# A change to a kernel

A Trainium2 kernel in raw Bass. Each change is traced through the code before it is run; then its result is given, and at the end why.

## The inputs

From the reference program:

~~~python
D_MODEL = 1024
BATCH = 1
SEQ = 512
DEPTH = 1
CHUNK = 64
Q_BLOCK = 128
HEAD_DIM = 64
N_DIFF_HEADS = 4
N_SB_HEADS = 8
DIFF_WIDTH = N_DIFF_HEADS * 2 * HEAD_DIM
SB_WIDTH = N_SB_HEADS * HEAD_DIM
MIX_WIDTH = DIFF_WIDTH + SB_WIDTH
IN_WIDTH = 3 * MIX_WIDTH
D_FF = 4 * D_MODEL
ROPE_THETA = 10000.0
NORM_EPS = 1e-6
N_MOD = 6
DEPTH_2 = 2
N_MIXERS = 2
EXPAND = 2
D_INNER = EXPAND * D_MODEL
CONV_WIDTH = 31
CONV_IN_PROJ = 3 * D_INNER
RET_HEADS = 4
RET_QK_DIM = D_MODEL // RET_HEADS
RET_V_DIM = D_INNER // RET_HEADS
RET_IN_PROJ = 2 * RET_HEADS * RET_QK_DIM + 2 * D_INNER
CHUNK_2 = 128
ROPE_BASE = 10000.0
EPS = 1e-6
N_CONV_LAYERS = (DEPTH_2 + 1) // 2
N_RET_LAYERS = DEPTH_2 // 2
_first_inputs = second_inputs
_narrow_inputs = second_inputs
M_HEADS = 8
M_DQK = 64
M_DV = 128
M_QK = M_HEADS * M_DQK
M_V = M_HEADS * M_DV
M_CONV = 4
S_HEADDIM = 64
S_INNER = D_MODEL
S_HEADS = S_INNER // S_HEADDIM
S_GROUPS = 4
S_STATE = 128
S_CONV = 4
D_FF_3 = 2752
FFN_CONV = 3
def setup_inputs(seed=0):
    out = dict(first_inputs(seed))
    for name, value in second_inputs(seed + 1).items():
        if name != "x":
            out[name + "_2"] = value
    for name, value in third_inputs(seed + 2).items():
        if name != "x":
            out[name + "_3"] = value
    return out
def setup_inputs(seed=0):
    import zlib
    import numpy as np
    out = dict(_drawn_inputs(seed))
    spreads = {}
    factors = {'mix_norm_g': 3.235, 'lambda_q1': 5.858, 'lambda_k2': 8.0, 'diff_subln_g': 4.43}
    for name, (base, spread) in spreads.items():
        noise = np.random.default_rng([zlib.crc32(name.encode()), seed]).standard_normal(out[name].shape)
        drawn = base * np.exp(spread * noise) if base else spread * noise
        out[name] = __import__('jax').numpy.asarray(drawn.astype(out[name].dtype))
    for name, factor in factors.items():
        out[name] = (out[name] * factor).astype(out[name].dtype)
    return out
~~~

## The kernel

This version passes the check below. Parts that the changes do not touch are left out, as marked.

~~~python
import math
from contextlib import ExitStack, contextmanager
import concourse.bass as bass
import numpy as np
from concourse import mybir
F32 = mybir.dt.float32
F32R = mybir.dt.float32r
I32 = mybir.dt.int32
ALU = mybir.AluOpType
ACT = mybir.ActivationFunctionType
AX_X = mybir.AxisListType.X
ds = bass.ds
P = 128
S = 512
NB = S // P
D = 1024
KC = D // P
TW = 256
# ... lines 19 to 23 left out
CONV_K = 31
# ... lines 25 to 32 left out
EXP_AND_LOG = "natural_log_exp_and_others"
def constants():
# ... lines 35 to 44 left out
    sq = {
# ... lines 46 to 58 left out
    rope = np.stack([np.cos(ang.astype(np.float64)), np.sin(ang.astype(np.float64))], 1).astype(f)
# ... lines 60 to 70 left out
def _two_pi_parts():
    rest, parts = 2.0 * math.pi, []
    for _ in range(3):
# ... lines 74 to 82 left out
def col(st, name, c, rows=P):
# ... lines 84 to 86 left out
def sems(nc, ctx, prefix, names):
# ... lines 88 to 99 left out
        self.ctx, self.programs, self.inner = ctx, {}, []
# ... lines 101 to 111 left out
    ctx = ExitStack()
    met, = sems(nc, ctx, name, "met")
    part = Part(ctx)
# ... lines 115 to 122 left out
    part.follow = follow
    return part
def zeroing(steps, passed=None):
    part = Part(ExitStack())
    done = [s for step in steps if isinstance(step, Part) for s in SEMS_OF.get(id(step.ctx), [])]
    @part.sync
    def _(sp):
        if passed:
            sp.wait_ge(*passed)
        for s in done:
            sp.sem_clear(s)
# ... lines 134 to 141 left out
    for n, part in enumerate(parts):
        before = meeting(nc, f"{name}{n}")
        for engine in ("sync", "gpsimd"):
# ... lines 145 to 152 left out
        def _(sp):
            for s in FINISHED:
                sp.sem_clear(s)
        for part in parts:
# ... lines 157 to 160 left out
    for part in parts:
        for p in [part] + part.inner:
            p.ctx.close()
    FINISHED[:] = CURRENT
    CURRENT.clear()
# ... lines 166 to 176 stand in the diff
        nonlocal r
        n = vec.shape[0]
        st.col0[name] = r
        full = n // P
        at = 0
# ... lines 182 to 214 left out
    part, beside_weights, columns, lam_part = (Part(c) for c in (ctx, *(ExitStack() for _ in range(3))))
    part.c_act = c_act
    part.first_turned = turned, 1
    @part.sync
    def _(sp):
        sp.dma_start(xt, t["x"][0].rearrange("(b p) n -> p b n", p=P)).then_inc(x_in, 16)
    @part.scalar
    def _(act):
        act.dma_start(st.small[:, 8:8 + KC], t["c"][0].rearrange("(k p) -> p k", p=P)).then_inc(c_in, 16)
        act.dma_start(st.squares[:, 0:2, :].rearrange("p s n -> p (s n)"), t["squares"][:, 0:2 * P]).then_inc(squares_in, 16)
        act.wait_ge(cleared, 1)
        for dst, src in first_moves:
            act.dma_start(dst, src).then_inc(first_rows_in, 16)
# ... lines 228 to 233 stand in the diff
    def small_loads(sp):
        sp.dma_start(st.squares[:, 2:, :].rearrange("p s n -> p (s n)"), t["squares"][:, 2 * P:]).then_inc(others_in, 16)
        for n, name in enumerate(("lambda_q1", "lambda_k1", "lambda_q2", "lambda_k2")):
            sp.dma_start(lam[:, n, :], t[name].to_broadcast([P, 64])).then_inc(lam_in, 16)
    @beside_weights.scalar
    def _(act):
        for dst, src in other_moves:
            act.dma_start(dst, src).then_inc(rows_in, 16)
        act.dma_start(st.inv_freq[:, :], t["inv_freq"]).then_inc(heads_in, 16)
        for n, (name, h) in enumerate((("m_i_bias_3", M_HEADS), ("m_f_bias_3", M_HEADS),
                                       ("s_dt_bias_3", S_HEADS), ("s_a_log_3", S_HEADS))):
            act.dma_start(st.heads[0:h, n:n + 1], t[name].rearrange("a h -> h a")).then_inc(heads_in, 16)
        act.dma_start(st.skip_row[:, :], t["s_d_3"].to_broadcast([P, S_HEADS])).then_inc(heads_in, 16)
    @lam_part.scalar
    def _(act):
        act.wait_ge(lam_done, 1)
        act.activation(st.small[:, 2:4], st.small[:, 0:2], ACT.Exp).then_inc(lam_done, 1)
# ... lines 251 to 256 stand in the diff
        pe.wait_ge(x_in, 16)
        for c in range(KC):
            if c >= 4:
                pe.wait_ge(x_out, c - 3)
            for b in range(NB):
                mm = pe.transpose(st.PS[:, c % 4, b * P:(b + 1) * P], xt[:, b, c * P:(c + 1) * P], st.ident)
            mm.then_inc(xt_turned, 1)
        pe.wait_ge(first_rows_in, 16 * len(first_moves))
        pe.transpose(st.PS[:, 7, 0:P], rows[:, 0, :], st.ident).then_inc(turned, 1)
    @part.vector
    def _(dve):
        for e, c in st.eps.items():
            ins = dve.memset(c, e)
        ins.then_inc(params_out, 1)
    @columns.tensor
    def _(pe):
        pe.wait_ge(rows_in, 16 * len(other_moves))
        for s in range(1, 8):
            mm = pe.transpose(st.PS[:, 4 + (s - 1) // 4, (s - 1) % 4 * P:(s - 1) % 4 * P + used[s]],
                              rows[0:used[s], s, :], st.ident[0:used[s], 0:used[s]])
        mm.then_inc(turned, 1)
    @columns.scalar
    def _(act):
        act.wait_ge(turned, 2)
        act.activation(st.params[:, P:5 * P], st.PS[:, 4, :], ACT.Copy)
        act.activation(st.params[:, 5 * P:n_rows], st.PS[:, 5, 0:tail_rows], ACT.Copy).then_inc(params_out, 1)
    @columns.vector
    def _(dve):
        dve.wait_ge(heads_in, 16 * n_heads)
        skips = st.skip_row.rearrange("p (c h) -> p h c", h=2)
        for half in range(2):
            rows_of = slice(64 * half, 64 * half + 64)
            dve.tensor_copy(st.skip[rows_of, :], skips[rows_of, half, :])
    @lam_part.vector
    def _(dve):
        dve.wait_ge(others_in, 16)
        for k, name in enumerate(("ident", "causal_neg", "strict_neg")):
            dve.tensor_copy(st.round_sq[:, k, :], st.sq[name])
# ... lines 295 to 297 left out
        dve.drain()
        dve.tensor_reduce(st.small[:, 0:1], lam[:, 4, :], AX_X, ALU.add)
        dve.tensor_reduce(st.small[:, 1:2], lam[:, 5, :], AX_X, ALU.add).then_inc(lam_done, 1)
        dve.wait_ge(lam_done, 2)
        dve.tensor_tensor(st.small[:, 4:5], st.small[:, 3:4], st.small[:, 2:3], ALU.subtract)
# ... lines 303 to 394 stand in the diff
        dve.drain()
# ... lines 396 to 416 stand in the diff
    def sum_later(n0, n1):
        sums_of = Part(ExitStack())
        @sums_of.tensor
        def _(pe):
            pe.wait_ge(later_added, n1)
            for n in range(n0, n1):
                for b in range(2):
                    mm = pe.matmul(st.PS[:, 6, 2 * (first + n) + b:2 * (first + n) + b + 1],
                                   later_sums[:, n, b * P:(b + 1) * P], st.ones[:, 0:1], start=True, stop=True)
            mm.then_inc(later_summed, 1)
        return sums_of
    bounds = (0, 4, 8, 11, later)
    later_pe = [sum_later(n0, n1) for n0, n1 in zip(bounds, bounds[1:])]
    later_end = Part(ExitStack())
    @later_end.vector
# ... lines 432 to 440 stand in the diff
    landed = sems(nc, ctx, name, " ".join(f"landed{n}" for n in range(N)))
    added, summed = sems(nc, ctx, name, "added summed")
    SLOT = lambda n: st.spare[:, (4 * n + 8) % 16:(4 * n + 8) % 16 + 4, :].rearrange("p c (h n) -> p (c h) n", h=2)
    sums = st.A[:, 16:18, :].rearrange("p c (h n) -> p (c h) n", h=2)
    odd = st.extra[:, 0, 0:TW]
    silu_c = st.small[:, 8:8 + KC]
    column = lambda n, b: st.PS[:, 7, 2 * (first + n) + b:2 * (first + n) + b + 1]
    w = t["ada_w"][0].rearrange("(k p) n -> p k n", p=P)
    def load(sp):
        sp.wait_ge(*memory_free)
        for n in range(N):
            sp.dma_start(SLOT(n), w[:, :, ds((first + n) * TW, TW)]).then_inc(landed[n], 16)
    def add_up(dve, n):
        dve.wait_ge(landed[n], 16)
# ... lines 455 to 463 left out
        dve.drain().then_inc(added, 1)
    def sum_up(pe):
        pe.wait_ge(added, N)
# ... lines 467 to 470 left out
    part = Part(ctx)
    @part.vector
    def _(dve):
        dve.wait_ge(summed, 1)
        a, b = 5 * KC, 6 * KC
        dve.tensor_tensor(st.mod[:, a:b], st.PS[:, 7, a:b],
                          st.params[:, st.col0["ada_b"] + a:st.col0["ada_b"] + b], ALU.add)
        dve.drain()
    return part, load, add_up, sum_up
def norm_part(nc, st, name, src, width, eps, gain, shift=None, out=None, split=None, centre=False,
              silu=False, times=None, tmp=None, scratch=None, src_ready=None, banks=(4, 5), banks_free=None):
    ctx = ExitStack()
    n = len(src)
    squared, added, rstd_in, scaled = sems(nc, ctx, name, "squared added rstd scaled")
    total, centred = sems(nc, ctx, name, "total centred") if centre else [None, None]
    silued, timed = sems(nc, ctx, name, "silued timed") if silu else [None] * 2
    hi_in, lo_in = sems(nc, ctx, name, "hi lo") if split else [None, None]
    scratch = st.spare[:, 0:6, :] if scratch is None else scratch
    mean, rstd = (scratch[:, k, :] for k in (4, 5))
    NSQ = 4
    TOTAL, SUMSQ = (st.PS[:, k, :] for k in banks)
    sq = scratch[:, 0:NSQ, :]
    y = out or tmp or src
    shift_after = bool(shift and out and not silu)
    part = Part(ctx)
    part.out_ready = lambda c: (scaled, c + 1)
    part.ready = lambda k: (lo_in, k + 1)
# ... lines 498 to 510 left out
    def _(act):
# ... lines 512 to 524 left out
        def hi(c):
# ... lines 526 to 532 left out
        for c in range(n + LAG):
            if c < n and (silu or split or shift_after):
                act.wait_ge(scaled, c + 1)
                if silu:
                    act.activation(y[c], y[c], ACT.Silu, bias=shift[c]).then_inc(silued, 1)
# ... lines 538 to 543 left out
    def _(dve):
        dve.drain()
        if centre:
# ... lines 547 to 549 left out
            for c in range(n):
                dve.tensor_tensor(src[c], src[c], mean, ALU.subtract).then_inc(centred, 1)
        dve.wait_ge(rstd_in, 1)
        b_folded = shift and not silu and not out
        def lo(c):
            dve.wait_ge(hi_in, c + 1)
            dve.scalar_tensor_tensor(split[1][c], y[c], shift[c] if b_folded else 0.0,
                                     split[0][c].bitcast(F32), ALU.add, ALU.subtract).then_inc(lo_in, 1)
        MULT, LO = 2, (5 if times else 3)
        dve.drain()
        for c in range(n + LO):
            if c < n:
                dve.scalar_tensor_tensor(y[c], src[c], gain[c], rstd, ALU.mult, ALU.mult).then_inc(scaled, 1)
            if times and 0 <= c - MULT < n:
                dve.wait_ge(silued, c - MULT + 1)
                dve.tensor_tensor(y[c - MULT], y[c - MULT], times[c - MULT], ALU.mult).then_inc(timed, 1)
# ... lines 566 to 612 stand in the diff
        self.shift, self.inner = shift, inner
        self.ctx = ExitStack()
        (self.raw_hi, self.raw_lo, self.squared, self.added, self.total, self.rstd_in, self.made, self.hi_in,
         self.lo_in) = sems(
            nc, self.ctx, name, "raw_hi raw_lo squared added total rstd made hi lo")
        self.shift_total, self.last_total = (1, 2) if shift else (None, 1)
        self.first_made = KC + 1
        if inner:
            self.mixed, self.gained, self.rescaled = sems(nc, self.ctx, name, "mixed gained rescaled")
        A = st.A
# ... lines 623 to 626 left out
        self.sq = [[A[:, scratch + 2 + 2 * k + j, :] for j in range(2)] for k in range(n)]
        self.wide = A[:, scratch + 6, :]
        self.first = A[:, scratch + 7:scratch + 9, :]
        self.sums = [st.PS[:, 6 + k, :] for k in range(n)]
        self.rstd = st.PS[:, 6, :]
        self.scales = [1.0] if not inner else [None, 1.0]
        src_seg.after = self.after_tile
        self.part = Part(self.ctx)
# ... lines 635 to 644 left out
    def scalar(self, act):
        st, X = self.st, self.st.X
# ... lines 647 to 674 left out
        act.activation(self.rstd, self.acc[0], ACT.Exp, scale=-0.5).then_inc(self.rstd_in, 1)
# ... lines 676 to 702 left out
    def vector(self, dve):
        st, X = self.st, self.st.X
# ... lines 705 to 716 left out
        def low(c):
            dve.wait_ge(self.hi_in, c + 1)
            dve.scalar_tensor_tensor(self.split[1][c], st.PS[:, 4 + c % 2, :], self.shift[c] if self.shift else 0.0,
                                     self.split[0][c].bitcast(F32), ALU.add, ALU.subtract).then_inc(self.lo_in, 1)
# ... lines 721 to 746 left out
        st = self.st
# ... lines 748 to 763 left out
class CentredNorm:
    EARLY, HALF = 6, 2
    def __init__(self, nc, st, name, src_seg, eps, gain, bias, split=None, pre=None, scratch=None):
        self.st, self.src, self.gain, self.bias, self.split, self.pre = st, src_seg, gain, bias, split, pre
        self.eps = eps * pre[1] if pre else eps
        self.ctx = ExitStack()
# ... lines 770 to 777 left out
        scratch = st.spare if scratch is None else scratch
        spare = lambda k: scratch[:, k, :]
        bank = lambda k: st.PS[:, k, :]
        self.acc, self.rest, self.rest_sq = spare(0), spare(1), spare(2)
        self.sq = [spare(k) for k in ((3, 4, 5, 6, 12, 13, 14, 15) if pre else range(3, 11))]
        self.own = [spare(7), spare(9), spare(8), spare(9), spare(8), spare(9), spare(10), spare(11)]
        self.TOTAL, self.SUMSQ, self.REST = bank(4), bank(5), bank(7)
# ... lines 785 to 787 left out
        self.rstd = bank(7) if split else spare(11)
        src_seg.after = self.after_tile
        src_seg.within = self.within_tile
        self.sums_at, self.squares_at, self.squares_within = (5, None, 0) if pre else (3, 7, 3)
        self.at = (0, 0) if pre else (0, 1)
        self.part = Part(self.ctx)
# ... lines 794 to 802 left out
    def after_tile(self, dve, i, p):
        X = self.st.X
# ... lines 805 to 830 left out
        pe.matmul(self.SUMSQ, self.st.ones, self.sq[c], start=(c == 0 and not self.pre),
                  stop=(c == KC - 1)).then_inc(self.summed, 1)
    def tensor(self, pe):
        X, ones = self.st.X, self.st.ones
        within = self.squares_within if self.src.rows > 7 * P else 0
# ... lines 836 to 852 left out
        st, X = self.st, self.st.X
# ... lines 854 to 869 left out
        act.activation(self.pivot, self.TOTAL, ACT.Copy, scale=1.0 / (self.EARLY * P)).then_inc(self.pivot_in, 1)
# ... lines 871 to 882 left out
        act.activation(self.sq[0], self.square_mean, ACT.Ln, bias=st.eps_col(self.eps))
        act.drain()
        act.activation(self.rstd, self.sq[0], ACT.Exp, scale=-0.5).then_inc(self.rstd_in, 1)
# ... lines 886 to 897 left out
        X = self.st.X
# ... lines 899 to 903 left out
        X = self.st.X
# ... lines 905 to 921 left out
        def low(c):
            dve.wait_ge(self.hi_in, c + 1)
            dve.scalar_tensor_tensor(self.split[1][c], X[:, c, :], self.bias[c], self.split[0][c].bitcast(F32),
                                     ALU.add, ALU.subtract).then_inc(self.lo_in, 1)
# ... lines 926 to 939 left out
    ctx = ExitStack()
    made, hi_in, lo_in = sems(nc, ctx, name, "made hi lo")
    part = Part(ctx)
    part.ready = lambda k: (lo_in, k + 1)
    @part.scalar
    def _(act):
        act.wait_ge(made, 1)
        for c in range(len(src)):
            act.activation(hi[c], src[c], ACT.Copy).then_inc(hi_in, 1)
    @part.vector
    def _(dve):
        dve.drain().then_inc(made, 1)
        for c in range(len(src)):
            dve.wait_ge(hi_in, c + 1)
            dve.tensor_tensor(lo[c], src[c], hi[c].bitcast(F32), ALU.subtract).then_inc(lo_in, 1)
    return part
class Phase:
    def __init__(self, col0, act=None, dve=None, order=None, takes=None, more=None, act_more=None, halves=None):
        self.col0, self.act, self.dve, self.more, self.act_more = col0, act, dve, more, act_more
        self.halves = halves
# ... lines 960 to 963 left out
    def __init__(self, w, rhs, rounds, phases, stride=2 * TW, mode="features", row0=0, rows=D, width=TW, ready=None, pieces=None):
        self.w, self.rhs, self.rounds, self.phases, self.mode = w, rhs, rounds, phases, mode
        self.row0, self.rows, self.stride, self.width, self.ready = row0, rows, stride, width, ready
# ... lines 967 to 974 left out
        self.kept_busy = 0
# ... lines 976 to 986 left out
        at = [q for q, ph in enumerate(self.phases) if ph.dve]
        return i * len(at) + (self.post0 + at.index(p) + 1)
    def staged_at(self, i, p):
        at = [q for q, ph in enumerate(self.phases) if ph.stages]
        return i * len(at) + (self.stage0 + at.index(p) + 1)
    def made_at(self, i, p):
        at = [q for q, ph in enumerate(self.phases) if ph.halves]
# ... lines 994 to 1004 left out
def tiles(w, rhs, n, col0, act=None, dve=None, **more):
    order, halves = more.pop("order", None), more.pop("halves", None)
# ... lines 1007 to 1034 left out
    for _ in range(n):
        pe.matmul(bank[:, 0:P], st.ones, st.ident, start=True, stop=True)
def weights_sems(nc, name):
    ctx = ExitStack()
# ... lines 1039 to 1041 left out
    landed, freed = weight_sems[0:2], weight_sems[2:4]
    split_done, multiplied, staged, posted, taken, asked, made, rounded, pair_split, bank_done = weight_sems[4:]
# ... lines 1044 to 1066 left out
        before = sum((g.base + q) % 2 == slot for q in range(p))
# ... lines 1068 to 1080 left out
        slot = t % 2
# ... lines 1082 to 1086 left out
        hi, lo = g.rhs
# ... lines 1088 to 1098 left out
        slot, (i, p) = t % 2, divmod(j, len(g.phases))
# ... lines 1100 to 1112 left out
        slot = g.base % 2
        return [2 * s + b for s in (slot, 1 - slot) for b in range(2)]
    part = Part(ctx)
    part.inner = [g for g in steps if isinstance(g, Part)]
# ... lines 1117 to 1337 left out
def to_chunks(st, c0, func=ACT.Copy, scale=1.0, step=4):
# ... lines 1339 to 1353 left out
def add_to_x(st, gate=None, x_scale=1.0):
# ... lines 1355 to 1366 left out
def rope_parts(nc, st, t, tables_free, groups=((0, 4, 1), (5, 2, 6), (3, 7))):
    ctx = ExitStack()
    tables_in, rotated, by_sin, done = sems(nc, ctx, "rope", "tables_in rotated by_sin done")
    cos, sin = st.spare[:, 0, :], st.spare[:, 1, :]
    ORDER = [c for g in groups for c in g]
    BANK = (4, 5, 7, 4, 5, 7, 5, 7)
# ... lines 1373 to 1376 left out
    def _(sp):
        sp.wait_ge(*tables_free)
        sp.dma_start(st.spare[:, 0:2, :], t["rope"]).then_inc(tables_in, 16)
    def group(chunks_of):
        part = Part(ExitStack())
        @part.tensor
        def _(pe):
            for c in chunks_of:
                n = ORDER.index(c)
                if BANK[n] in BANK[:n]:
                    pe.wait_ge(by_sin, max(k for k in range(n) if BANK[k] == BANK[n]) + 1)
                pe.matmul(ROTATED(c), st.sq["rot"], st.A[:, c, :], start=True, stop=True).then_inc(rotated, 1)
# ... lines 1389 to 1401 left out
def attention_part(nc, st, rope_done, hi, lo):
    ctx = ExitStack()
    (scored, maxed, exped, weighted, turned, wt_copied, summed, squared, ss_in, rstd_in, head_out) = sems(
        nc, ctx, "diff", "scored maxed exped weighted turned wt_copied summed squared ss rstd head_out")
    z_in, logged, sp_in, joined, suffixed, a_in, pv_done, pair_out, opened, hi_in, lo_in = sems(
        nc, ctx, "stick", "z logged softplus joined suffixed a pv pair_out opened hi lo")
    later_of, first_of = (lambda h: 2 * h + 1), (lambda h: 2 * h + 2)
    DH, SH, scale = DIFF_W // P, 8, 64 ** -0.5
# ... lines 1410 to 1413 left out
    cols = lambda n: st.cols[:, 16 * (n % 2):16 * (n % 2) + 16]
    TURNED, D_OUT, S_OUT = st.PS[:, 5, :], st.PS[:, 6, :], st.PS[:, 7, :]
    SCORES = lambda m: st.PS[:, 3 + m, :]
    AREA = 1280
    START = (0, 512, 1024, 896)
    flat = lambda a: a.rearrange("p c n -> p (c n)")[:, 0:AREA]
    Z, L, SP, AW = flat(st.PS[:, 0:3, :]), flat(st.spare[:, 1:4, :]), flat(st.spare[:, 4:7, :]), flat(st.spare[:, 7:10, :])
    JOINED = st.spare[:, 10, 0:2 * P]
    first, later = (lambda a: a[:, 0:S]), (lambda a: a[:, S:AREA])
# ... lines 1423 to 1427 left out
    part = Part(ctx)
    part.ready = lambda k: (lo_in, SPLIT.index(k) + 1)
    part.all_split = lo_in, KC
    part.k_order = SPLIT
    part.first_head_done = head_out, 1
# ... lines 1433 to 1674 left out
        def low(c):
            dve.wait_ge(hi_in, SPLIT.index(c) + 1)
            dve.tensor_tensor(lo[c], RESULT[c], hi[c].bitcast(F32), ALU.subtract).then_inc(lo_in, 1)
# ... lines 1678 to 1707 left out
    ctx = ExitStack()
# ... lines 1709 to 1714 left out
    def _(sp):
        sp.wait_ge(*memory_free)
        sp.dma_start(posi, t["positions_2"].to_broadcast([P, S])).then_inc(pos_in, 16)
    @sines.scalar
    def _(act):
        act.wait_ge(angled, 1)
        act.activation(sin, ang, ACT.Sin)
        act.activation(half_sin, ang, ACT.Sin, scale=0.5).then_inc(sine, 1)
# ... lines 1723 to 1768 left out
    def _(sp):
        sp.wait_ge(*rotated)
        sp.dma_start(st.spare[:, 0:4, :], t["decay"]).then_inc(decay_in, 16)
# ... lines 1772 to 1855 left out
    def _(pe):
        pe.wait_ge(decayed, NB * RET_HEADS)
        pe.wait_ge(copied, NB * RET_HEADS)
    @release.scalar
    def _(act):
        act.wait_ge(normed, NB * RET_HEADS)
# ... lines 1862 to 1927 left out
def mlstm_part(nc, st, beside, next_beside):
# ... lines 1929 to 1937 left out
    SS, T, LN, R, FLOOR = (table(k) for k in range(5))
# ... lines 1939 to 2139 left out
    def _(dve):
        dve.wait_ge(turned, 1)
        dve.tensor_scalar(st.cols[:, 0:64], st.PS[:, 6, 0:64], -1.0, None, ALU.mult)
        dve.tensor_copy(st.cols[:, 64:128], st.PS[:, 6, 64:128])
        dve.tensor_copy(st.spare[:, 9, 64:192], st.PS[:, 6, 128:256])
        dve.drain().then_inc(cols_in, 1)
# ... lines 2146 to 2180 left out
    def _(pe):
        pe.wait_ge(*banks_free)
        for c in range(first, first + 4):
            pe.wait_ge(*x_ready(c))
            for b in range(NB):
                mm = pe.transpose(st.PS[:, 4 + c % 4, b * P:(b + 1) * P], st.A[:, 16 + c, b * P:(b + 1) * P], st.ident)
            mm.then_inc(turned, 1)
    @part.vector
    def _(dve):
        for c in range(first, first + 4):
            dve.wait_ge(turned, c - first + 1)
            dve.tensor_tensor(XT[:, :, c * P:(c + 1) * P].rearrange("p b (r n) -> p b r n", r=2),
                              st.PS[:, 4 + c % 4, :].rearrange("p (b r n) -> p b r n", b=NB, r=2),
                              dt[:, :, 2 * c:2 * c + 2].unsqueeze(3).to_broadcast([P, NB, 2, 64]),
                              ALU.mult).then_inc(scaled, 1)
# ... lines 2196 to 2249 left out
    def _(act):
        for b in range(NC):
            act.wait_ge(bt_in, b + 1)
            act.activation(BT[b], st.PS[:, 4 + b, :], ACT.Copy).then_inc(bt_kept, 1)
        act.wait_ge(end_in, 1)
        act.activation(st.spare[:, 9, 192:256], st.PS[:, 7, 0:64], ACT.Copy).then_inc(dec_in, 1)
# ... lines 2256 to 2259 left out
    def _(pool):
        pool.wait_ge(*x_done)
        for b in range(NC - 1):
            decayed_input(pool, b)
    @last_input.gpsimd
    def _(pool):
        pool.wait_ge(s_in, 1)
        decayed_input(pool, NC - 1)
    @kept_early.scalar
    def _(act):
        act.wait_ge(s_in, 1)
        act.activation(STATE[0], S_NEW, ACT.Copy).then_inc(state_in, 1)
        for g in range(2):
            act.wait_ge(cb_in, g + 1)
            act.activation(st.A[:, 24 + g, :], scores(g), ACT.Copy).then_inc(kept, 1)
# ... lines 2275 to 2423 left out
    def _(act):
        for c in range(8):
            act.wait_ge(*src_ready(c))
            act.activation(SQ(c), src[c], ACT.Square).then_inc(squared, 1)
    @part.tensor
    def _(pe):
        pe.wait_ge(squared, 8)
        for g in range(S_GROUPS):
            pe.matmul(st.PS[:, 4 + g, :], st.ones, SQ(2 * g), start=True, stop=False)
            pe.matmul(st.PS[:, 4 + g, :], st.ones, SQ(2 * g + 1), start=False, stop=True).then_inc(ss_in, 1)
# ... lines 2434 to 2665 left out
def conv_module_steps(nc, st, w, rhs, rescale):
# ... lines 2667 to 2677 left out
    BESIDE = len(PROD)
    LAST = 3
    DIAGONAL = range(BESIDE + 1, BESIDE + 9, 2)
# ... lines 2681 to 2807 left out
def conv_norm_parts(nc, st, name, src, eps, gain, shift, times, split, conv_in):
# ... lines 2809 to 2814 left out
    EARLY, BY_POOL, HALF, RING = 10, 10, 8, 5
# ... lines 2816 to 2818 left out
    TOTAL, SUMSQ, REST = st.PS[:, 0, :], st.PS[:, 1, :], st.PS[:, 2, :]
# ... lines 2820 to 2854 left out
    def _(act):
# ... lines 2856 to 2875 left out
        def hi(c):
# ... lines 2877 to 2894 left out
    def low(dve, c):
        dve.wait_ge(hi_in, c + 1)
        dve.scalar_tensor_tensor(split[1][c], src[c], 0.0, split[0][c].bitcast(F32), ALU.add,
                                 ALU.subtract).then_inc(lo_in, 1)
# ... lines 2899 to 2956 left out
def gated_ffn_steps(nc, st, t, H, B, last_B, first_ready):
# ... lines 2958 to 2963 left out
    def pair(g, j0, rounds, width, ready, F, join=False):
# ... lines 2965 to 3008 left out
        c0 = g * D + j0 * P
# ... lines 3010 to 3018 left out
    opening = Part(ExitStack())
# ... lines 3020 to 3042 left out
def program(nc, t, out):
# ... lines 3044 to 3049 left out
    with ctx:
# ... lines 3051 to 3069 left out
        mod = sb("mod", [P, 64])
# ... lines 3071 to 3088 left out
        X = chunks(st.X, 0, KC)
        H, B = (st.Hh, st.Hl), (st.Bh, st.Bl)
        halves = lambda pair: (chunks(pair[0], 0, KC), chunks(pair[1], 0, KC))
        both = (chunks(st.Hh, 0, 8) + chunks(st.Bh, 0, 8), chunks(st.Hl, 0, 8) + chunks(st.Bl, 0, 8))
        pcols = lambda name, n, first=0: [col(st, name, first + c) for c in range(n)]
        mcols = lambda k: [st.mod[:, 8 * k + c:8 * k + c + 1] for c in range(KC)]
        gcols = lambda k: [st.gain[:, 8 * k + c:8 * k + c + 1] for c in range(KC)]
# ... lines 3096 to 3105 stand in the diff
            dv = wide_tiles(w_in, H, 1, 1024, to_tokens(tokens(8, 4)))
            sq = tiles(w_in, H, 2, 1536, act=to_chunks(st, 12, scale=0.125))
            sk = tiles(w_in, H, 2, 2048, act=to_chunks(st, 16))
            sv = wide_tiles(w_in, H, 1, 2560, to_tokens(tokens(20, 4)))
# ... lines 3110 to 3124 stand in the diff
            @part.vector
            def _(dve):
                vector_halves(st, dve, st.mod[:, 24:32])
                a, b = (st.col0[name] for name in ("final_norm_g", "conv_norm_2"))
                dve.tensor_tensor(st.gain_3_4[:, 0:KC], st.params[:, a:a + KC], st.params[:, b:b + KC], ALU.mult)
                dve.tensor_scalar(st.gain_3_4[:, KC:2 * KC], st.params[:, a:a + KC], D ** -0.5, None, ALU.mult)
# ... lines 3131 to 3133 left out
        def second_steps(attention, done):
# ... lines 3135 to 3183 left out
            tables, sines, turn, rotated = rotary_parts(
# ... lines 3185 to 3206 left out
        def third_steps():
# ... lines 3208 to 3212 left out
            def to_parts(e, acc, i, p):
# ... lines 3214 to 3216 left out
                hi = st.Bh[:, ds(i * 4 + 2 * p, 2), :]
# ... lines 3218 to 3247 left out
        def fourth_steps():
# ... lines 3249 to 3273 left out
                def _(act):
                    for j, x in enumerate(waiting):
                        act.activation(st.A[:, 2 * j:2 * j + 2, :], x, ACT.Sigmoid)
                    act.drain()
# ... lines 3278 to 3288 left out
            turn, front, kept_early, last_input, mamba = mamba_parts(
# ... lines 3290 to 3309 left out
                def _(act):
                    for b in range(2):
                        act.activation(held_z[b], held_z[b], ACT.Silu).then_inc(activated, 1)
                @part.vector
                def _(dve):
                    for b in range(2):
                        dve.wait_ge(activated, b + 1)
                        y = st.A[:, 16 + b, :]
                        dve.tensor_tensor(y, y, held_z[b], ALU.mult).then_inc(times, 1)
# ... lines 3319 to 3359 left out
~~~

## The check

Each version is built for the chip and then run in the instruction-level simulator with its race detector on. The run must end, and the outputs must be finite and agree with the reference within bounds. A version can fail by a data race, a semaphore race, a deadlock, NaN or inf, wrong values, a read of memory that it has not written, or a refusal by the build. The simulator fills memory that was never written with NaN and refuses most reads of bytes that still belong to an earlier tile. The race detector takes semaphore waits and drains, with what follows from them, as order. Queue order serves between TensorE's matmuls and transposes, except in the row-tile case below; on another engine it does not order a compute instruction's write after an earlier compute instruction's read, whatever the distance. It also counts as data races, when nothing orders them, two engines on one PSUM bank and 32-partition quadrant, reads included; two matmuls from different row tiles of one tiling mode into one bank and quadrant; and two Pool instructions in which different Q7 cores both read or both write the same 16 partitions, the cores being counted from each operand's start partition. A wait on an engine's compute instruction covers its earlier compute instructions. Most reads of SBUF or PSUM bytes last written under another tensor's name are refused, padding included.

## Change 1, to the kernel above

~~~diff
--- before.py
+++ after.py
@@ -166,11 +166,13 @@
 def load_parts(nc, st, t):
     ctx = ExitStack()
     (cleared, lam_in, heads_in, rows_in, x_in, turned, params_out, xt_turned, x_out,
-     lam_done, c_in, c_act, squares_in, first_rows_in, others_in) = sems(
+     lam_done, c_in, c_act, squares_in, first_rows_in, others_in, rstd_in, scaled) = sems(
         nc, ctx, "ld", "cleared lam_in heads_in rows_in x_in turned params_out xt_turned x_out lam_done c_in c_act "
-                 "squares_in first_rows_in others_in")
+                 "squares_in first_rows_in others_in rstd scaled")
     rows = st.A[:, 22:24, :].rearrange("p c (s n) -> p (c s) n", s=4)
     xt = st.A[:, 2:10, :].rearrange("p (b c) n -> p b (c n)", b=NB)
+    xr = st.A[:, 10:18, :].rearrange("p (b c) n -> p b (c n)", b=NB)
+    squares_of, logs, rstd = (st.cols[:, n * NB:(n + 1) * NB] for n in range(3))
     lam = st.extra[:, 1, :].rearrange("p (v n) -> p v n", n=64)
     moves, r, st.col0 = [], 0, {}
     def place(name, vec):
@@ -228,6 +230,15 @@
         silu_c = st.small[:, 8:8 + KC]
         act.wait_ge(c_in, 16)
         act.activation(silu_c, silu_c, ACT.Silu).then_inc(c_act, 1)
+        act.wait_ge(x_in, 16)
+        for b in range(NB):
+            act.activation(xr[:, b, :], xt[:, b, :], ACT.Square, accum_out=squares_of[:, b:b + 1])
+        act.preload_act_table_set(EXP_AND_LOG)
+        act.drain()
+        act.wait_ge(params_out, 1)
+        act.activation(logs, squares_of, ACT.Ln, bias=st.eps_col(1e-6), scale=1.0 / D)
+        act.drain()
+        act.activation(rstd, logs, ACT.Exp, scale=-0.5).then_inc(rstd_in, 1)
         for c in range(KC):
             act.wait_ge(xt_turned, c + 1)
             act.activation(st.X[:, c, :], st.PS[:, c % 4, :], ACT.Copy).then_inc(x_out, 1)
@@ -251,6 +262,9 @@
     @part.gpsimd
     def _(pool):
         pool.memset(rows.rearrange("p s n -> p (s n)"), 0.0).then_inc(cleared, 1)
+        pool.wait_ge(rstd_in, 1)
+        for b in range(NB):
+            pool.tensor_scalar(xr[:, b, :], xt[:, b, :], rstd[:, b:b + 1], 1.0, ALU.mult, ALU.mult).then_inc(scaled, 1)
     @part.tensor
     def _(pe):
         pe.wait_ge(squares_in, 16)
@@ -303,92 +317,126 @@
         dve.drain()
         dve.tensor_scalar(st.neg_lam, st.small[:, 4:5], -LAMBDA_INIT, None, ALU.add)
         dve.tensor_scalar(st.subln, col(st, "diff_subln_g", 0), 1.0 - LAMBDA_INIT, None, ALU.mult)
-    part.eps_in = params_out, 1
+    part.rows = xr
+    part.rows_in = scaled, NB
     return part, small_loads, beside_weights, columns, lam_part
-def modulation_parts(nc, st, t, c_act, first_turned, norm_sum):
+def opening_parts(nc, st, t, load, hi, lo, scratch):
     ctx = ExitStack()
-    SLOT = lambda s: st.raw_slot(s) if s < 2 else LATER_SLOT(s - 2)
-    LATER_SLOT = lambda s: st.spare[:, 4 * s:4 * s + 4, :].rearrange("p c (h n) -> p (c h) n", h=2)
-    N, BY_PE = 4, (2, 5)
+    N, ROUNDS, PAIRS = 4, 2, 4
+    SLOT = lambda s: st.spare[:, 4 * s:4 * s + 4, :].rearrange("p c (h n) -> p (c h) n", h=2)
+    ORDER = [n for p in range(PAIRS) for n in (p, PAIRS + p)]
+    BY_PE, BY_BOTH, HALF = (1, 2), 7, KC // 2
+    by_dve = [0, 4, 5, 6, 3, 7]
+    assert sorted([*by_dve, *BY_PE]) == sorted(ORDER)
     landed = sems(nc, ctx, "ada", " ".join(f"landed{s}" for s in range(N)))
     free = sems(nc, ctx, "ada", " ".join(f"free{s}" for s in range(N)))
-    asked, added, by_pe, later_added, later_summed = sems(
-        nc, ctx, "ada", "asked added by_pe later_added later_summed")
+    asked, added, pair_summed, gain_in, copied, later_added, later_summed = sems(
+        nc, ctx, "ada", "asked added pair_summed gain copied later_added later_summed")
+    turned, y_in, hi_in, lo_in = sems(nc, ctx, "n1", "turned y hi lo")
     first = 2 * D // TW
     later = 5 * D // TW - first
-    rounds, by_dve = first // N, [n for n in range(first) if n not in BY_PE]
     silu_c = st.small[:, 8:8 + KC]
     sums = st.A[:, 24:24 + len(by_dve), :].rearrange("p c (h n) -> p (c h) n", h=2)
     later_sums = st.A[:, 24:32, :].rearrange("p c (h n) -> p (c h) n", h=2)
     odd_sum = st.extra[:, 0, 0:TW]
+    BANK = lambda n, b: 6 if (n, b) == (BY_BOTH, 1) else 6 + n % PAIRS % 2
+    column = lambda n, b: st.PS[:, BANK(n, b), 2 * n + b:2 * n + b + 1]
+    TURNED = lambda c: st.PS[:, 4 + c % 2, :]
+    y = lambda c: scratch[:, c % 4, :]
+    DVE_FROM = KC - 2
+    gain, shift = st.gain, st.mod
     w = t["ada_w"][0].rearrange("(k p) n -> p k n", p=P)
-    part, credits, rest, later_v = (Part(c) for c in (ctx, *(ExitStack() for _ in range(3))))
+    part, credits, later_v = (Part(c) for c in (ctx, *(ExitStack() for _ in range(2))))
     assert later % N == 0
-    def load(sp, slot, s, turn, c0):
+    def fetch(sp, s, turn, c0):
         sp.wait_ge(free[s], turn + 1)
         sp.sem_inc(asked, 1)
-        sp.dma_start(slot, w[:, :, ds(c0, TW)]).then_inc(landed[s], 16)
+        sp.dma_start(SLOT(s), w[:, :, ds(c0, TW)]).then_inc(landed[s], 16)
+    def fetch_first(sp, j):
+        fetch(sp, j % N, j // N, ORDER[j] * TW)
+    def load_later(sp, n):
+        fetch(sp, n % N, n // N + ROUNDS, (first + n) * TW)
+    def wait_landed(e, n):
+        j = ORDER.index(n)
+        e.wait_ge(landed[j % N], 16 * (j // N) + 16)
+        return j % N
     @part.sync
     def _(sp):
-        for n in range(first):
-            load(sp, SLOT(n % N), n % N, n // N, n * TW)
-        sp.wait_ge(free[0], rounds + 1)
-    def second_slot_free(sp):
-        sp.wait_ge(free[1], rounds + 1)
-    def load_later(sp, n):
-        if n < 2:
-            sp.wait_ge(free[2 + n], rounds + 1)
-        load(sp, LATER_SLOT(n % N), n % N, n // N + rounds, (first + n) * TW)
+        for j in range(2):
+            fetch_first(sp, j)
     @credits.gpsimd
     def _(pool):
         for s in range(N):
             pool.nop().then_inc(free[s], 1)
+    def turn_rows(pe, c):
+        if c >= 2:
+            pe.wait_ge(hi_in, c - 1)
+            if c - 2 >= DVE_FROM:
+                pe.wait_ge(y_in, c - 1 - DVE_FROM)
+        for b in range(NB):
+            mm = pe.transpose(TURNED(c)[:, b * P:(b + 1) * P], load.rows[:, b, c * P:(c + 1) * P], st.ident)
+        mm.then_inc(turned, 1)
+    def add_up(pe, n):
+        pe.wait_ge(added, by_dve.index(n) + 1)
+        for b in range(2):
+            for odd in range(2):
+                mm = pe.matmul(column(n, b), sums[:, 2 * by_dve.index(n) + odd, b * P:(b + 1) * P], st.ones[:, 0:1],
+                               start=(odd == 0 and n != BY_BOTH), stop=(odd == 1))
+                if n == BY_BOTH and b == 0 and odd == 0:
+                    mm.then_inc(free[ORDER.index(n) % N], 1)
+        return mm
+    def products(pe, n, ks):
+        s = wait_landed(pe, n)
+        for b in range(2):
+            for k in ks:
+                mm = pe.matmul(column(n, b), SLOT(s)[:, k, b * P:(b + 1) * P], silu_c[:, k:k + 1],
+                               start=(k == ks[0]), stop=(k == KC - 1 and len(ks) == KC))
+        return mm, free[s]
+    def whole(pe, n):
+        mm, freed = products(pe, n, range(KC))
+        mm.then_inc(freed, 1)
     @part.tensor
     def _(pe):
-        column = lambda n, b: st.PS[:, 6, 2 * n + b:2 * n + b + 1]
-        def add_up(k):
-            pe.wait_ge(added, k + 1)
-            for b in range(2):
-                for odd in range(2):
-                    mm = pe.matmul(column(by_dve[k], b), sums[:, 2 * k + odd, b * P:(b + 1) * P],
-                                   st.ones[:, 0:1], start=(odd == 0), stop=(odd == 1))
-            return mm
-        def whole(n):
-            pe.wait_ge(landed[n % N], 16 * (n // N) + 16)
-            for b in range(2):
-                for k in range(KC):
-                    mm = pe.matmul(column(n, b), SLOT(n % N)[:, k, b * P:(b + 1) * P], silu_c[:, k:k + 1],
-                                   start=(k == 0), stop=(k == KC - 1))
-            mm.then_inc(free[n % N], 1)
-        pe.wait_ge(c_act, 1)
-        whole(BY_PE[0])
-        for c in range(KC // 2):
-            norm_sum(pe, c)
-        add_up(0)
-        for c in range(KC // 2, KC):
-            norm_sum(pe, c)
-        add_up(1)
-        whole(BY_PE[1])
-        for k in range(2, len(by_dve)):
-            mm = add_up(k)
-        mm.then_inc(by_pe, 1)
-    def accumulate(dve, tile, even, odd):
-        for k in range(KC):
+        pe.wait_ge(load.c_act, 1)
+        add_up(pe, 0)
+        add_up(pe, 4).then_inc(pair_summed, 1)
+        pe.wait_ge(*load.rows_in)
+        turn_rows(pe, 0)
+        turn_rows(pe, 1)
+        pe.wait_ge(copied, 1)
+        whole(pe, 1)
+    def among_chunks(pe, k):
+        if k == 2:
+            turn_rows(pe, 2)
+            turn_rows(pe, 3)
+            add_up(pe, 5).then_inc(pair_summed, 1)
+            whole(pe, 2)
+            add_up(pe, 6).then_inc(pair_summed, 1)
+        elif k == 4:
+            turn_rows(pe, 4)
+            turn_rows(pe, 5)
+            add_up(pe, 3)
+            pe.wait_ge(gain_in, PAIRS - 1)
+            products(pe, BY_BOTH, range(HALF, KC))
+        elif k == 6:
+            add_up(pe, BY_BOTH).then_inc(pair_summed, 1)
+            turn_rows(pe, 6)
+            turn_rows(pe, 7)
+    def accumulate(dve, tile, even, odd, ks=range(KC)):
+        for k in ks:
             a = odd if k % 2 else even
             if k < 2:
                 dve.tensor_scalar(a, tile[:, k, :], silu_c[:, k:k + 1], None, ALU.mult)
             else:
                 dve.scalar_tensor_tensor(a, tile[:, k, :], silu_c[:, k:k + 1], a, ALU.mult, ALU.add)
-            if k % 2 and k < KC - 1:
+            if k % 2 and k < ks[-1]:
                 dve.drain()
-    @part.vector
-    def _(dve):
-        dve.wait_ge(c_act, 1)
-        for k, n in enumerate(by_dve):
-            dve.wait_ge(landed[n % N], 16 * (n // N) + 16)
-            accumulate(dve, SLOT(n % N), sums[:, 2 * k, :], sums[:, 2 * k + 1, :])
-            dve.drain().then_inc(added, 1)
-            dve.sem_inc(free[n % N], 1)
+    def add_tile(dve, n):
+        s, at = wait_landed(dve, n), 2 * by_dve.index(n)
+        accumulate(dve, SLOT(s), sums[:, at, :], sums[:, at + 1, :], range(HALF if n == BY_BOTH else KC))
+        dve.drain().then_inc(added, 1)
+        if n != BY_BOTH:
+            dve.sem_inc(free[s], 1)
     def bias_and_gain(dve, a, b, norm, name):
         dve.tensor_tensor(st.mod[:, a:b], st.PS[:, 6, a:b],
                           st.params[:, st.col0["ada_b"] + a:st.col0["ada_b"] + b], ALU.add)
@@ -396,21 +444,73 @@
         g = st.params[:, st.col0[name]:st.col0[name] + KC]
         dve.scalar_tensor_tensor(st.gain[:, norm * KC:(norm + 1) * KC],
                                  st.mod[:, 24 * norm + 8:24 * norm + 16], 1.0, g, ALU.add, ALU.mult)
-    @rest.vector
+    def pair_of_columns(dve, p):
+        two = lambda a, at: a[:, at:at + 2 * KC].rearrange("p (s c) -> p s c", s=2)[:, :, 2 * p:2 * p + 2]
+        at = st.col0["ada_b"]
+        dve.wait_ge(pair_summed, p + 1)
+        if PAIRS + p == BY_BOTH:
+            for n, b in ((p, 0), (p, 1), (BY_BOTH, 0), (BY_BOTH, 1)):
+                c = 2 * n + b
+                dve.tensor_tensor(st.mod[:, c:c + 1], column(n, b), st.params[:, at + c:at + c + 1], ALU.add)
+        else:
+            dve.tensor_tensor(two(st.mod, 0), two(st.PS[:, 6 + p % 2, :], 0), two(st.params, at), ALU.add)
+        dve.drain()
+        g = st.params[:, st.col0["mix_norm_g"] + 2 * p:st.col0["mix_norm_g"] + 2 * p + 2]
+        dve.scalar_tensor_tensor(st.gain[:, 2 * p:2 * p + 2], st.mod[:, KC + 2 * p:KC + 2 * p + 2], 1.0, g,
+                                 ALU.add, ALU.mult)
+        dve.drain().then_inc(gain_in, 1)
+    def low(dve, c):
+        dve.wait_ge(hi_in, c + 1)
+        dve.tensor_tensor(lo[c], y(c), hi[c].bitcast(F32), ALU.subtract).then_inc(lo_in, 1)
+    @part.vector
     def _(dve):
-        dve.wait_ge(*first_turned)
+        dve.wait_ge(load.c_act, 1)
+        add_tile(dve, 0)
+        add_tile(dve, 4)
+        dve.wait_ge(*load.first_turned)
         dve.tensor_copy(st.params[:, 0:P], st.PS[:, 7, 0:P])
-        dve.wait_ge(by_pe, 1)
-        dve.drain()
-        bias_and_gain(dve, 0, 2 * KC, 0, "mix_norm_g")
+        dve.drain().then_inc(copied, 1)
+        pair_of_columns(dve, 0)
+        low(dve, 0)
+        low(dve, 1)
+        add_tile(dve, 5)
+        pair_of_columns(dve, 1)
+        add_tile(dve, 6)
+        low(dve, 2)
+        low(dve, 3)
+        pair_of_columns(dve, 2)
+        add_tile(dve, 3)
+        add_tile(dve, 7)
+        low(dve, 4)
+        low(dve, 5)
+        pair_of_columns(dve, 3)
+        for c in range(DVE_FROM, KC):
+            dve.wait_ge(turned, c + 1)
+            dve.tensor_scalar(y(c), TURNED(c), gain[:, c:c + 1], shift[:, c:c + 1], ALU.mult, ALU.add).then_inc(y_in, 1)
+        dve.drain()
+        for c in range(DVE_FROM, KC):
+            low(dve, c)
+    @part.scalar
+    def _(act):
+        for c in range(KC):
+            act.wait_ge(gain_in, c // 2 + 1)
+            act.wait_ge(turned, c + 1)
+            if c < DVE_FROM:
+                if c >= 4:
+                    act.wait_ge(lo_in, c - 3)
+                act.activation(y(c), TURNED(c), ACT.Identity, bias=shift[:, c:c + 1], scale=gain[:, c:c + 1])
+            else:
+                act.wait_ge(y_in, c - DVE_FROM + 1)
+            act.activation(hi[c], TURNED(c), ACT.Identity, bias=shift[:, c:c + 1],
+                           scale=gain[:, c:c + 1]).then_inc(hi_in, 1)
     @later_v.vector
     def _(dve):
         dve.drain()
         with dve.Fori(0, later // N) as i:
             for s in range(N):
-                dve.wait_ge(landed[s], i * 16 + 16 * (rounds + 1))
+                dve.wait_ge(landed[s], i * 16 + 16 * (ROUNDS + 1))
                 even = later_sums[:, ds(i * N + s, 1), :]
-                accumulate(dve, LATER_SLOT(s)[:, :, :], even.rearrange("p a n -> p (a n)"), odd_sum)
+                accumulate(dve, SLOT(s), even.rearrange("p a n -> p (a n)"), odd_sum)
                 dve.drain().then_inc(free[s], 1)
                 dve.tensor_tensor(even.rearrange("p a n -> p (a n)"), even.rearrange("p a n -> p (a n)"), odd_sum, ALU.add)
                 dve.drain().then_inc(later_added, 1)
@@ -432,9 +532,9 @@
     def _(dve):
         dve.wait_ge(later_summed, len(later_pe))
         bias_and_gain(dve, 2 * KC, 5 * KC, 1, "ffn_norm_g")
-    part.second_slot_free = second_slot_free
-    first_slot_read = free[0], rounds + 1 + later // N
-    return credits, part, rest, load_later, later_v, later_pe, later_end, first_slot_read
+    first_slot_read = free[0], ROUNDS + 1 + later // N
+    return (credits, part, fetch_first, among_chunks, lambda k: (lo_in, k + 1), load_later, later_v, later_pe, later_end,
+            first_slot_read)
 def last_modulation_parts(nc, st, t, name, memory_free):
     ctx = ExitStack()
     N, first = D // TW, 5 * D // TW
@@ -566,47 +666,6 @@
             if split and c >= LO:
                 lo(c - LO)
     return part
-def first_norm_parts(nc, st, src, eps, gain, shift, hi, lo, scratch, eps_in):
-    ctx = ExitStack()
-    squared, added, rstd_in, scaled, hi_in, lo_in = sems(nc, ctx, "n1", "squared added rstd scaled hi lo")
-    sums, apply = Part(ctx), Part(ExitStack())
-    SUMSQ, rstd = st.PS[:, 5, :], st.PS[:, 5, :]
-    y = [st.PS[:, 4, :], st.PS[:, 7, :]]
-    def norm_sum(pe, c):
-        pe.wait_ge(squared, c + 1)
-        pe.matmul(SUMSQ, st.ones, scratch[:, c % 4, :], start=(c == 0), stop=(c == KC - 1)).then_inc(added, 1)
-    @sums.scalar
-    def _(act):
-        act.drain()
-        for c in range(KC):
-            if c >= 4:
-                act.wait_ge(added, c - 3)
-            act.activation(scratch[:, c % 4, :], src[c], ACT.Square).then_inc(squared, 1)
-        act.wait_ge(added, KC)
-        act.wait_ge(*eps_in)
-        act.activation(scratch[:, 0, :], SUMSQ, ACT.Ln, bias=st.eps_col(eps), scale=1.0 / D)
-        act.drain()
-        act.activation(rstd, scratch[:, 0, :], ACT.Exp, scale=-0.5).then_inc(rstd_in, 1)
-    @apply.scalar
-    def _(act):
-        for c in range(KC):
-            act.wait_ge(scaled, c + 1)
-            act.activation(hi[c], y[c % 2], ACT.Identity, bias=shift[c]).then_inc(hi_in, 1)
-    @apply.vector
-    def _(dve):
-        def low(c):
-            dve.wait_ge(hi_in, c + 1)
-            dve.scalar_tensor_tensor(lo[c], y[c % 2], shift[c], hi[c].bitcast(F32),
-                                     ALU.add, ALU.subtract).then_inc(lo_in, 1)
-        dve.wait_ge(rstd_in, 1)
-        dve.drain()
-        for c in range(KC + 2):
-            if c >= 2:
-                low(c - 2)
-                dve.drain()
-            if c < KC:
-                dve.scalar_tensor_tensor(y[c % 2], src[c], gain[c], rstd, ALU.mult, ALU.mult).then_inc(scaled, 1)
-    return sums, apply, norm_sum, lambda k: (lo_in, k + 1)
 class EarlyNorm:
     def __init__(self, nc, st, name, src_seg, eps, gain, split, shift=None, inner=None, scratch=19):
         self.nc, self.st, self.src, self.eps, self.gain, self.split = nc, st, src_seg, eps, gain, split
@@ -3096,10 +3155,8 @@
         tokens = lambda a, n: st.A[:, a:a + n, :].rearrange("p (b c) n -> p b (c n)", b=NB)
         def first_steps():
             load, small_loads, beside_weights, columns, lam_part = load_parts(nc, st, t)
-            norm_sums, norm1, norm_sum, norm1_ready = first_norm_parts(
-                nc, st, X, 1e-6, gcols(0), mcols(0), *halves(H), st.A[:, 16:22, :], load.eps_in)
-            slots_free, mod_products, mod_rest, load_later, mod_later, mod_sums, mod_end, slot_read = modulation_parts(
-                nc, st, t, load.c_act, load.first_turned, norm_sum)
+            (slots_free, opening, fetch_first, among_chunks, norm1_ready, load_later, mod_later, mod_sums, mod_end,
+             slot_read) = opening_parts(nc, st, t, load, *halves(H), st.A[:, 18:22, :])
             w_in = t["w_in"][0]
             dq = tiles(w_in, H, 2, 0, act=to_chunks(st, 0), ready=norm1_ready)
             dk = tiles(w_in, H, 2, 512, act=to_chunks(st, 4))
@@ -3110,15 +3167,16 @@
             beside = ((), (0, 1), (2, 3), (), (4,), (5, 6), (7,), (8, 9), (10,), (11,), (), ())
             for seg, at in ((dq, 0), (dk, 2), (dv, 4), (sq, 6), (sk, 8), (sv, 10)):
                 seg.beside_load = lambda sp, i, p, at=at: [load_later(sp, n) for n in beside[at + p]]
-            dq.beside_load = lambda sp, i, p: mod_products.second_slot_free(sp) if p == 0 else [small_loads(sp), *(load_later(sp, n) for n in beside[1])]
+            dq.beside_load = lambda sp, i, p: [fetch_first(sp, j) for j in range(2, 8)] if p == 0 else \
+                [small_loads(sp), *(load_later(sp, n) for n in beside[1])]
             dq.by_pairs = True
-            dq.kept_busy = 8
+            dq.within = lambda pe, i, p, k: among_chunks(pe, k) if p == 0 else None
             rope_tables, rope, rope_done = rope_parts(nc, st, t, slot_read)
             sv.amid_wide = {(0, 3): rope[1].programs.pop("tensor"), (1, 0): mod_sums[3].programs.pop("tensor"),
                             (1, 1): rope[2].programs.pop("tensor")}
             attention = attention_part(nc, st, rope_done, *halves(H))
-            return (slots_free, load, norm_sums, mod_products, mod_rest), [
-                norm1, lam_part, mod_later, dq, beside_weights, dk, dv, mod_sums[0], columns, sq, mod_sums[1], sk, rope_tables, mod_sums[2], rope[0], sv,
+            return (slots_free, load), [
+                opening, lam_part, mod_later, dq, beside_weights, dk, dv, mod_sums[0], columns, sq, mod_sums[1], sk, rope_tables, mod_sums[2], rope[0], sv,
                 rope[1], rope[2], mod_end, attention]
         def shift_columns():
             part = Part(ExitStack())
~~~

### Trace

1. Hunks in order.
 - `load_parts`: new semaphores `rstd_in`, `scaled`; `xr` = A[10:18] viewed as [128,4,1024]; `squares_of`, `logs`, `rstd` = `st.cols` 0:4, 4:8, 8:12.
 - Load scalar: four Squares with `accum_out`, a table preload, Ln, Exp, all ahead of the X copies. Load gpsimd: four row scalings into `xr`. `eps_in` is replaced by `rows`, `rows_in`.
 - `modulation_parts` becomes `opening_parts`: slots are now `st.spare` 4s:4s+4, tiles run in `ORDER`, columns go to PSUM banks 6 and 7, turned rows to banks 4 and 5, `y` is A[18:22].
 - `first_norm_parts` goes. In `first_steps`, tiles 2..7 are fetched in `dq.beside_load`, `dq.within` is set, `kept_busy` goes.

2. Load part. Is the scratch output of Square ordered before Pool writes `xr`? ACT writes `xr`, drains, runs Ln, drains, then Exp increments `rstd_in`. Pool has `pool.wait_ge(rstd_in, 1)`. ACT's `wait_ge(params_out, 1)` is met by the DVE eps memset; the other increment is in `columns.scalar`, later on ACT itself, so it cannot meet this wait. Ln reads all four accumulators after `act.drain()`. Pool's operands are SBUF only, and each instruction spans the same 128 partitions, so each core keeps its own 16.

3. Could the load part block? PE chunk 4 needs `x_out`, which ACT gives only after Exp. ACT needs `x_in`, `cleared` and the eps memset, and none of these needs PE. No cycle.

4. A map: xt 2:10, xr 10:18, y 18:22, rows 22:24, sums 24:30. They are disjoint. `dq` evacuates to A[0:4], over xt chunks 2 and 3. Their last readers are Pool (`scaled`) and PE; PE waits `(scaled, 4)` before turning rows, so dq's output follows both.

5. Slots. `ORDER` = 0,4,1,5,2,6,3,7, so slot 0 holds tiles 0,2; slot 1 holds 4,6; slot 2 holds 1,3; slot 3 holds 5,7. Each `free[s]` gets one credit and two releases. Slot 0: DVE (0), PE `whole(2)`. Slot 1: DVE, DVE. Slot 2: PE `whole(1)`, DVE (3). Slot 3: DVE (5), then the first matmul of `add_up(7)`. Every one reaches 3, as `load_later` turn 2 expects. Different engines increment one semaphore, but the second release needs the second landing, which follows the wait for 2. For tile 7 the releasing matmul waits `added` 6, covering DVE's reads, and it follows `products` on PE, where matmuls complete in program order. `landed` for the later loop starts at 48 = 16*(2+1), and `first_slot_read` is 2+1+3 = 6; both agree.

6. `added` numbering: DVE calls `add_tile` on 0,4,5,6,3,7, which is `by_dve`. `add_up(5)` waits 3, `add_up(3)` waits 5, `add_up(7)` waits 6. For tile 7, `ks=range(4)` drains after k=1 and then at the end, so both halves exist.

7. Banks 6 and 7: does DVE read one while PE writes it?
 - Bank 7 first holds the load's transposed rows. DVE copies them and increments `copied`; PE waits for that before `whole(1)` writes bank 7.
 - Pair 0 reads bank 6. The next bank 6 write is `whole(2)` at k=2, after `turn_rows(2)` waited `hi_in` 1, which needed `gain_in` 1.
 - Pair 1 reads bank 7 after `pair_summed` 2. The next bank 7 write is `add_up(3)`, after `turn_rows(4)` waited `hi_in` 3; chunk 2 on ACT needs `gain_in` 2.
 - Pair 2 reads bank 6. `products(7)` writes column 15 of bank 6 only after `pe.wait_ge(gain_in, PAIRS - 1)`.
 - Pair 3 reads both banks after `pair_summed` 4. PE then turns rows into banks 4 and 5 only.

8. Do `has_written` bits spoil tile 7, whose group stays open from k=4 to k=6? Its columns are 14 in bank 7 and 15 in bank 6. A start matmul clears bits over the whole bank and the written quadrants, as the Trainium skill's PSUM page says, so two open groups in one bank would conflict; they have one bank each. Between `products` and `add_up(7)`, no printed start goes to 6 or 7. The sums therefore add. For the other tiles each group closes before the next start, and clearing leaves data.

9. Banks 4 and 5. PE chunk c waits `hi_in` c-1, so ACT has finished both reads of chunk c-2. For chunks 6 and 7 DVE reads first and ACT waits `y_in` 1 or 2; DVE may then read bank 5 while ACT reads bank 4, which are different banks.

10. Buffer `y`. ACT writes y(4) into row 0 after `lo_in` 1, y(5) into row 1 after 2. DVE writes y(6) into row 2, which DVE `low(2)` read earlier; queue order does not serve there, but `pair_of_columns(2)` ends in `dve.drain()`. y(6) and y(7) are drained before `low` reads them.

11. Pair slices. For p=0, view [2,8] cut 0:2 gives columns 0,1,8,9, tiles 0 and 4. `gain` = (mod+1)*g, and hi is gain*turned+shift; x was scaled by rstd already, so the value is the old norm's.

12. Deadlock trial with the hook in `dq`. k=2: turn 2 and 3, `add_up(5)`, `whole(2)`, `add_up(6)`. DVE passes pair 1, then `add_tile(6)`, giving `added` 4. ACT chunks 2,3 follow `gain_in` 2. k=4: turn 4,5, `add_up(3)` needs DVE past `low(3)` and pair 2, whose `pair_summed` 3 came at k=2. k=6: `add_up(7)` needs DVE `add_tile(7)` only; then pair 3, `gain_in` 4, chunks 6,7. It advances if the hook for k runs before the ready wait for k. Sync fetch 6 needs `whole(1)` and fetch 7 needs `add_tile(5)`, both reachable without a hook.

13. Who splits dq's weights is in lines left out. DVE cannot be required: `mod_later` stands before `dq` on its queue and waits for tiles loaded beside later segments. ACT's role is not printed; where `within` is called is not printed either. `CentredNorm` already sets `src_seg.within`.

14. Removed waits. dq writes banks 0-3 where ACT read the X transposes: its start waits `lo_in` 1, behind `hi_in` 1, behind ACT's copies. `later_sums` overwrites `sums` after DVE waited `pair_summed` 4, covering PE's reads.

15. Weighing: no printed line yields a race, a lost sum or a stale read. The riskiest new access is tile 7's split accumulation, closed by `BANK` giving column 15 bank 6 and by the wait on `gain_in`. The remaining doubt is a hang through the unseen hook placement or an ACT weight split. The forecast is a pass.

Verdict before the run: it passes the check (chance of passing: 77 in 100).

### Result

The version passed the check. It also gave the right result on a Trainium2 chip.

## Why change 1 passed

A near version failed with a data race:

~~~text
PsumBankConflict: PSUM bank conflict (core 0): PE WRITE(PS) and the earlier DVE READ(PS) both use PSUM bank 7, partitions 0-31, and nothing orders them: the earlier instruction is DVE instruction #20 and engine PE is only synchronized with DVE instructions through #19.
Prior Instruction I-275 : DVE TensorCopy wait:S[ld_turned]>=1 out=[dt.float32@params_set:[[1024, 128], [1, 128]]] in=[dt.float32@PS_set+3584:[[4096, 128], [1, 128]]] 
[cut]
~~~

From that version to this one (the hunks that bear on the fault; 5 others are left out):

~~~diff
--- before.py
+++ after.py
@@ -331,6 +331,6 @@
     landed = sems(nc, ctx, "ada", " ".join(f"landed{s}" for s in range(N)))
     free = sems(nc, ctx, "ada", " ".join(f"free{s}" for s in range(N)))
-    asked, added, pair_summed, gain_in, later_added, later_summed = sems(
-        nc, ctx, "ada", "asked added pair_summed gain later_added later_summed")
+    asked, added, pair_summed, gain_in, copied, later_added, later_summed = sems(
+        nc, ctx, "ada", "asked added pair_summed gain copied later_added later_summed")
     turned, y_in, hi_in, lo_in = sems(nc, ctx, "n1", "turned y hi lo")
     first = 2 * D // TW
@@ -404,4 +404,5 @@
         turn_rows(pe, 0)
         turn_rows(pe, 1)
+        pe.wait_ge(copied, 1)
         whole(pe, 1)
     def among_chunks(pe, k):
@@ -462,5 +470,5 @@
         dve.wait_ge(*load.first_turned)
         dve.tensor_copy(st.params[:, 0:P], st.PS[:, 7, 0:P])
-        dve.drain()
+        dve.drain().then_inc(copied, 1)
         pair_of_columns(dve, 0)
         low(dve, 0)
~~~

The easiest break was PSUM bank 7. The load part transposes `rows[:, 0, :]` into `st.PS[:, 7, 0:P]`, and DVE copies it into `st.params[:, 0:P]`. This change also puts modulation columns in bank 7, and the first such write is `whole(pe, 1)`, since 6 + 1 % 4 % 2 = 7. In the kernel before the change the columns of `modulation_parts` all lay in bank 6, so none of its column writes met that copy.

The order is now kept by `dve.drain().then_inc(copied, 1)` after the copy and `pe.wait_ge(copied, 1)` just before `whole(pe, 1)`. The near version had a bare drain and no wait. Its message names a DVE TensorCopy, I-275, which reads `PS_set+3584` after `ld_turned`, as instruction #20, with PE synchronized only through #19. That fits: PE's last wait on DVE was `added` 2, inside `add_up(pe, 4)`, issued before the copy. The PE instruction's text is cut; `whole(pe, 1)` is the likely writer.

The rule comes from the message and the Trainium skill's PSUM page: two engines on one bank and 32-partition quadrant must be ordered, even at different columns.

The trace in hindsight. The forecast was right. Step 7 decided it: its first item pairs DVE's copy out of bank 7 with `copied` ahead of `whole(1)`, exactly the pair that the near version left unordered. One slip, on which nothing rested: step 1 says that tiles 2..7 are fetched in `dq.beside_load`, but 2..7 are positions in `ORDER`, that is tiles 1, 5, 2, 6, 3 and 7. Recounted and correct: three increments on each `free[s]`, `landed` 48, `first_slot_read` 6, the `added` waits of 3, 5 and 6, and columns 14 and 15 in banks 7 and 6. Steps 12 and 13 rested on left-out lines, namely where `within` is called and who splits dq's weights; step 14 also relied on the unprinted ready wait. The pass settles the hang doubted there: no deadlock arose.

To carry over. When a change moves TensorE output into a PSUM bank that another engine still reads for another purpose, find the wait that orders the first new write after that read. An earlier wait on the same engine, issued before the read, does not cover it.
